# A change to a kernel

A Trainium2 kernel in raw Bass. Each change is traced through the code before it is run; then its result is given, and at the end why.

## The inputs

From the reference program:

~~~python
D_MODEL = 1024
BATCH = 1
SEQ = 1024
DEPTH = 1
DEC_BATCH = 8
DEC_SEQ = 8
PAST_LEN = 1024
PAGE_SIZE = 128
SB_HEADS = 8
SB_HEAD_DIM = 64
SB_WIDTH = SB_HEADS * SB_HEAD_DIM
SB_BLOCK = 128
SB_BIAS_INIT = -6.0
GLA_HEADS = 4
GLA_KEY_DIM = 64
GLA_VAL_DIM = 128
GLA_QK_WIDTH = GLA_HEADS * GLA_KEY_DIM
GLA_V_WIDTH = GLA_HEADS * GLA_VAL_DIM
GLA_GATE_RANK = 16
GLA_GATE_TEMP = 16.0
GLA_CHUNK = 16
MIX_WIDTH = SB_WIDTH + GLA_V_WIDTH
D_FF = 4 * D_MODEL
NORM_EPS = 1e-6
IN_SPLITS = (SB_WIDTH, SB_WIDTH, SB_WIDTH, GLA_QK_WIDTH, GLA_QK_WIDTH, GLA_V_WIDTH, GLA_V_WIDTH, GLA_GATE_RANK)
IN_WIDTH = 3 * SB_WIDTH + 2 * GLA_QK_WIDTH + 2 * GLA_V_WIDTH + GLA_GATE_RANK
kernel_name = "stickbreak_gla_hybrid_step"
_drawn_inputs = setup_inputs
def setup_inputs(seed: int = 0) -> dict:
    key = jax.random.key(seed)
    ks = jax.random.split(key, 24)
    n_pages = PAST_LEN // PAGE_SIZE
    n_used = DEC_BATCH * n_pages
    n_phys = n_used + max(1, n_used // 4)
    f32 = jnp.float32
    nrm = lambda k, s, sc: jax.random.normal(k, s, f32) * sc
    perm = jax.random.permutation(ks[7], n_phys)[:n_used].astype(jnp.int32)
    return {
        "x_prompt": nrm(ks[0], (BATCH, SEQ, D_MODEL), 1.0),
        "x_sample": nrm(ks[1], (DEC_BATCH, DEC_SEQ, D_MODEL), 1.0),
        "c_prompt": nrm(ks[2], (BATCH, D_MODEL), 1.0),
        "c_sample": nrm(ks[3], (DEC_BATCH, D_MODEL), 1.0),
        "cache_k": nrm(ks[4], (DEPTH, n_phys, PAGE_SIZE, SB_HEADS, SB_HEAD_DIM), 1.0),
        "cache_v": nrm(ks[5], (DEPTH, n_phys, PAGE_SIZE, SB_HEADS, SB_HEAD_DIM), 1.0),
        "state_gla": nrm(ks[6], (DEPTH, DEC_BATCH, GLA_HEADS, GLA_KEY_DIM, GLA_VAL_DIM), 0.3),
        "page_table": perm.reshape(DEC_BATCH, n_pages),
        "w_ada": nrm(ks[8], (DEPTH, D_MODEL, 6 * D_MODEL), 0.5 * D_MODEL ** -0.5),
        "b_ada": nrm(ks[9], (DEPTH, 6 * D_MODEL), 0.01),
        "g_mix": 1.0 + nrm(ks[10], (DEPTH, D_MODEL), 0.02),
        "w_in": nrm(ks[11], (DEPTH, D_MODEL, IN_WIDTH), D_MODEL ** -0.5),
        "b_sb": SB_BIAS_INIT + nrm(ks[20], (DEPTH, SB_HEADS), 0.5),
        "w_gla_gate": nrm(ks[12], (DEPTH, GLA_GATE_RANK, GLA_QK_WIDTH), GLA_GATE_RANK ** -0.5),
        "b_gla_gate": nrm(ks[13], (DEPTH, GLA_QK_WIDTH), 0.01),
        "g_gla_out": 1.0 + nrm(ks[14], (DEPTH, GLA_VAL_DIM), 0.02),
        "w_out": nrm(ks[15], (DEPTH, MIX_WIDTH, D_MODEL), MIX_WIDTH ** -0.5),
        "g_ffn": 1.0 + nrm(ks[16], (DEPTH, D_MODEL), 0.02),
        "w_up": nrm(ks[17], (DEPTH, D_MODEL, D_FF), D_MODEL ** -0.5),
        "w_down": nrm(ks[18], (DEPTH, D_FF, D_MODEL), D_FF ** -0.5),
        "g_final": 1.0 + nrm(ks[19], (D_MODEL,), 0.02),
    }
def setup_inputs(seed=0):
    import zlib
    import numpy as np
    out = dict(_drawn_inputs(seed))
    spreads = {}
    factors = {'cache_k': 3.261,
     'b_sb': 7.384,
     'b_gla_gate': 8.0,
     'g_gla_out': 26.539,
     'g_ffn': 6.151,
     'g_final': 7.956}
    for name, (base, spread) in spreads.items():
        noise = np.random.default_rng([zlib.crc32(name.encode()), seed]).standard_normal(out[name].shape)
        drawn = base * np.exp(spread * noise) if base else spread * noise
        out[name] = __import__('jax').numpy.asarray(drawn.astype(out[name].dtype))
    for name, factor in factors.items():
        out[name] = (out[name] * factor).astype(out[name].dtype)
    return out
~~~

## The kernel

This version passes the check below. Parts that the changes do not touch are left out, as marked.

~~~python
from contextlib import ExitStack, contextmanager
import concourse.bass as bass
from concourse import mybir
F32 = mybir.dt.float32
F32R = mybir.dt.float32r
BF16 = mybir.dt.bfloat16
ALU = mybir.AluOpType
ACT = mybir.ActivationFunctionType
P = 128
D = 1024
KD = D // P
TP = 1024
NSEQ, NEW = 8, 8
TS = NSEQ * NEW
T = TP + TS
NT = TP // P
# ... lines 17 to 20 left out
GH, GK, GV = 4, 64, 128
# ... lines 22 to 31 left out
SUB = 32
# ... lines 33 to 42 left out
class Program:
# ... lines 44 to 62 left out
    def sb(self, name, shape, dt=F32, ctx=None):
        made = (ctx or self.ctx).enter_context(self.nc.sbuf_tensor(name, shape, dt))
        size = 1
        for n in shape[1:]:
            size *= n
        self.offsets[name] = self.nc.sbuf_base - 4 * size
# ... lines 69 to 71 left out
    def over(self, name, size, dt, tensor, at=0):
        offset = self.offsets[self.names[id(tensor)]] + 4 * at
        return self.nc.alloc_sbuf_tensor_at(name, [P, size], dt, offset=offset)[:]
    def sem(self, name):
        return self.nc.alloc_semaphore(name=name)
    @contextmanager
    def part(self):
        before = self.nc.snapshot_sems()
# ... lines 80 to 84 left out
def seq_row(a, n=NSEQ, w=NEW):
    return a.rearrange("p (s o) -> p s o", o=1).to_broadcast([P, n, w])
# ... lines 87 to 91 left out
class Panels:
# ... lines 93 to 104 left out
    def first_lo(self, pool):
        pool.wait_ge(self.hi_done, 1)
        pool.tensor_tensor(self.lo[0][:], self.raw[0][:], self.hi[0][:], ALU.subtract).then_inc(self.lo_done, 1)
# ... lines 108 to 118 left out
def add_bias(dve, g, bank, c0, tile, n):
    bias = g.vecT[:, VEC_B + tile:VEC_B + tile + n].rearrange("p (m o) -> p m o", o=1).to_broadcast([P, n, NMOD])
    src = bank[:, c0:c0 + n * NMOD].rearrange("p (m r) -> p m r", m=n)
    return dve.tensor_tensor(g.modT[:, tile:tile + n, :], src, bias, ALU.add)
def scale_gain(dve, g, mul, part, at):
    gain = g.vecT[:, at:at + KD].rearrange("p (k o) -> p k o", o=1).to_broadcast([P, KD, NMOD])
    return dve.scalar_tensor_tensor(out=mul[:], in0=g.modT[:, part * KD:(part + 1) * KD, :], scalar=1.0, in1=gain,
                                    op0=ALU.add, op1=ALU.mult)
class FirstNorm:
# ... lines 128 to 179 left out
    def normed(self, dve, i):
        n = P if i < 8 else TS
        dve.wait_ge(self.s_rstd, self.at(i))
        dve.tensor_scalar(self.x[i][0:n], self.x[i][0:n], self.ss[0:n, i:i + 1], None, ALU.mult).then_inc(self.s_xn, 1)
# ... lines 184 to 211 left out
    def low(self, dve, u):
# ... lines 213 to 220 left out
        if self.on_dve(u):
            at_least(dve, self.s_lo, u - 2)
            dve.tensor_scalar(t, self.bank(u)[:, 0:w], g.mul1[:, k, 0:1], g.mod(SH1, k), ALU.mult, ALU.add).then_inc(self.s_td, 1)
# ... lines 224 to 226 left out
        dve.tensor_tensor(g.op_lo[:, k, cols], t, g.op_hi[:, k, cols], ALU.subtract).then_inc(self.s_lo, 1)
    def samples(self, dve, u):
        g = self.g
        rows = lambda a: a.rearrange("p k (s o) -> p k s o", o=1).to_broadcast([P, KD, NSEQ, NEW])
# ... lines 231 to 234 left out
        dve.tensor_tensor(seqs, self.bank(u).rearrange("p (k s t) -> p k s t", k=KD, s=NSEQ), rows(g.mul1[:, :, 1:NMOD]),
                          ALU.mult).then_inc(self.s_dt, 1)
# ... lines 237 to 241 left out
        dve.tensor_tensor(lo, xsn, hi, ALU.subtract).then_inc(self.s_lo, 1)
def stage_start(g, w_in, n1):
    nc, io = g.nc, g.io
    NCH = 2 * D // 512
    with ExitStack() as ctx:
# ... lines 247 to 270 left out
        with nc.Block() as block:
# ... lines 272 to 326 left out
            def _(dve):
# ... lines 328 to 336 left out
                dve.tensor_tensor(g.cT[:, :, 0:NMOD], cx[:], spare[:], ALU.mult).then_inc(s_silu, 1)
# ... lines 338 to 389 left out
def stage_project_in(g, w, hT_hi, hT_lo, n1, vst):
# ... lines 391 to 395 left out
    N9 = NT + 1
# ... lines 397 to 400 left out
    groups += [(p, tt, 0) for p in range(V0, NP) for tt in range(N9)]
# ... lines 402 to 406 left out
    GATE_AT = NF + N9
# ... lines 408 to 411 left out
    with ExitStack() as ctx:
        stg = [g.sb(f"in_stage{i}", [P, T], ctx=ctx) for i in range(4)]
        knat = g.sb("in_k", [P, N9, SB], ctx=ctx)
# ... lines 415 to 417 left out
        nx, bc = (free[:, i * 2 * T:(i + 1) * 2 * T].rearrange("p (m t) -> p m t", m=2) for i in range(2))
# ... lines 419 to 438 left out
        with nc.Block() as block:
            @block.sync
            def _(sp):
# ... lines 442 to 444 left out
                def store_tokens(dst_p, dst_s, src, stored=s_vo):
                    sp.dma_start(dst_p.rearrange("(n p) c -> p n c", p=P), src[:, 0:NT, :]).then_inc(stored, 16)
                    sp.dma_start(dst_s, src[0:TS, NT, :]).then_inc(stored, 16)
                sp.dma_start(wg[:], io["w_gla_gate"][0]).then_inc(s_wg, 16)
                for p in range(NP):
# ... lines 450 to 456 left out
                    if p == V0:
                        sp.wait_ge(s_kc[0], NU // 2)
                        sp.wait_ge(s_kc[1], NU // 2)
                        sp.dma_start(io["k_prompt"].rearrange("l b (n p) h d -> p (l b n) (h d)", p=P), knat[:, 0:NT, :]).then_inc(s_ko, 16)
                        sp.dma_start(io["k_sample"].rearrange("l s t h d -> (l s t) (h d)"), knat[0:TS, NT, :]).then_inc(s_ko, 16)
# ... lines 462 to 469 left out
                sp.dma_start(g.logdecay, bc).then_inc(s_go, 16)
# ... lines 471 to 478 left out
            def _(pool):
                for p in range(1, NP):
# ... lines 481 to 489 left out
                    pool.tensor_tensor(w.lo[p % 2][:, :, 0:n], w.raw[p % 2][:, :, 0:n], w.hi[p % 2][:, :, 0:n],
                                       ALU.subtract).then_inc(w.lo_done, 1)
            @block.tensor
            def _(pe):
# ... lines 494 to 496 left out
                def turn(u):
# ... lines 498 to 502 left out
                    for i in range(4 * b, min(4 * b + 4, N9)):
                        m = P if i < NT else TS
                        last = pe.transpose(g.bank[NB + u % 2][0:m, (i - 4 * b) * P:(i - 4 * b + 1) * P], stg[f % 4][:, i * P:i * P + m], g.ident[:])
                    last.then_inc(s_kt, 1)
                for j, (p, m, c) in enumerate(groups):
# ... lines 508 to 513 left out
                    for k in range(KD):
# ... lines 515 to 523 left out
                        else:
                            n = P if m < NT else TS
# ... lines 526 to 545 left out
            def evacuate(eng, copy, mine):
                def k_turn(u):
# ... lines 548 to 553 left out
                    else:
                        copy(knat[0:TS, NT, c0:c0 + P], src[0:TS, 0:P]).then_inc(s_kc[mine], 1)
                def group(j):
# ... lines 557 to 567 left out
                    else:
                        n = P if m < NT else TS
# ... lines 570 to 572 left out
            def in_order(mine, group, k_turn, extra, unit, stats, gate):
                for j in range(len(groups)):
                    extra(j)
                    gate(j - GATE_AT)
# ... lines 577 to 586 left out
            def _(dve):
# ... lines 588 to 591 left out
                def gate(u):
                    if u == -1:
                        dve.tensor_scalar(negb[:], g.vecT[:, 16:18], -1.0, None, ALU.mult).then_inc(s_gd, 1)
                    if u == 10:
                        dve.wait_ge(s_ga, 9)
                        dve.scalar_tensor_tensor(out=flat(nx), in0=flat(nx), scalar=0.0, in1=flat(bc), op0=ALU.max,
                                                 op1=ALU.add).then_inc(s_gd, 1)
                    if u in (12, 14):
                        m = (u - 12) // 2
                        dve.wait_ge(s_rs, 3)
                        dve.wait_ge(s_gd, 2)
                        dve.tensor_tensor_scan(bc[:, m, :], reset[:], nx[:, m, :], 0.0, ALU.mult, ALU.add).then_inc(s_gd, 1)
                in_order(1, group, k_turn, lambda j: None, lambda u: n1.low(dve, u), lambda i: n1.normed(dve, i), gate)
            @block.scalar
            def _(act):
# ... lines 607 to 620 left out
                def gate(u):
                    if 0 <= u - 1 < len(GATES):
                        m, c = GATES[u - 1]
                        t0, tw = CHUNKS[c]
                        if u == 1:
                            act.wait_ge(s_ko, 32)
                            act.wait_ge(s_gd, 1)
                        act.wait_ge(s_gp, u)
                        act.activation(nx[:, m, t0:t0 + tw], g.bank[NB + (u - 1) % 2][:, 0:tw], ACT.Identity, scale=-1.0,
                                       bias=negb[:, m:m + 1]).then_inc(s_ga, 1)
                    if u == 7:
                        act.wait_ge(s_ga, 6)
                        act.activation(bc, nx, ACT.Abs).then_inc(s_ga, 1)
                    if u == 8:
                        act.wait_ge(s_ga, 7)
                        act.activation(bc, bc, ACT.Exp, scale=-1.0).then_inc(s_ga, 1)
                    if u == 9:
                        act.wait_ge(s_ga, 8)
                        act.activation(bc, bc, ACT.Ln, bias=1.0).then_inc(s_ga, 1)
                in_order(0, group, k_turn, split, lambda u: n1.high(act, u), lambda i: n1.stats(act, i), gate)
    return s_vl
class PairOperands:
# ... lines 643 to 660 left out
    def streamed(self, ctx):
# ... lines 662 to 666 left out
        self.v = sb("pa_v", [P, NT, SB])
        self.bias = sb("pa_bias_rows", [P, HEADS, P], F32R)
    def load_bias(self, sp):
        sp.dma_start(self.b[:], self.g.io["b_sb"].to_broadcast([P, HEADS])).then_inc(self.s_b, 16)
# ... lines 671 to 673 left out
    def load_values(self, sp):
        v = self.g.io["v_prompt"].rearrange("l b (n p) h d -> p (l b n) (h d)", p=P)
        for half in (slice(4, NT), slice(0, 4)):
            sp.dma_start(self.v[:, half, :], v[:, half, :]).then_inc(self.s_v, 16)
    def scale(self, pool, p, slot):
        pool.wait_ge(self.loaded[slot], 32 * (p // 2 + 1))
        pool.tensor_scalar(self.q[slot][:], self.q[slot][:], HD ** -0.5, 0.0, ALU.mult, ALU.add).then_inc(self.scaled, 1)
# ... lines 681 to 696 left out
    def bias_rows(self, dve):
# ... lines 698 to 700 left out
        dve.tensor_tensor(self.b[:], self.b[:], self.b_hi[:].bitcast(F32), ALU.subtract).then_inc(self.s_bd, 1)
        dve.wait_ge(self.s_bd, 2)
        dve.wait_ge(self.s_bz, 1)
        for r, src in ((0, self.b_hi[:].bitcast(F32)), (32, self.b[:]), (64, self.b_hi[:].bitcast(F32)), (96, self.b[:])):
            row = src[r:r + 1].rearrange("p (h o) -> p h o", o=1).to_broadcast([1, HEADS, P])
            dve.tensor_copy(self.bias[r:r + 1], row).then_inc(self.s_bd, 1)
def stage_project_gla_and_sample_attention(g, prompt, s_vl):
# ... lines 708 to 712 left out
    with ExitStack() as ctx:
# ... lines 714 to 785 left out
        with nc.Block() as block:
            @block.sync
            def _(sp):
                sp.dma_start(table[:], io["page_table"].rearrange("s (o n) -> o (s n)", o=1)).then_inc(s_tab, 16)
                sp.dma_start(raw[0][:], w_in[:, TILES[0]:TILES[0] + P].rearrange("(k p) c -> p k c", p=P)).then_inc(s_raw[0], 16)
                sp.dma_start(bsb[:], io["b_sb"].to_broadcast([33, HEADS])).then_inc(s_bsb, 16)
# ... lines 792 to 819 left out
            def _(pool):
# ... lines 821 to 841 left out
                def low(i):
                    pool.wait_ge(s_hi, i + 1)
                    pool.tensor_tensor(wlo[i % 2][:], raw[i % 2][:], whi[i % 2][:], ALU.subtract).then_inc(s_lo, 1)
# ... lines 845 to 1022 left out
            def _(dve):
                dve.wait_ge(s_hi, 1)
                dve.tensor_tensor(wlo[0][:], raw[0][:], whi[0][:], ALU.subtract).then_inc(s_lo, 1)
                dve.wait_ge(s_bsb, 16)
                dve.wait_ge(s_c, 7)
                b = bsb[:].rearrange("o (j h q) -> o j h q", j=1, q=1).to_broadcast([33, NPAGE, HEADS, NEW])
# ... lines 1029 to 1031 left out
                dve.tensor_tensor(brow[32:33], b[32:33], brow[32:33], ALU.subtract).then_inc(s_cd, 1)
# ... lines 1033 to 1037 left out
                for h in range(2):
                    rows = slice(h * HD, (h + 1) * HD)
                    src = qnew[rows].rearrange("k p (s q) -> k p s q", s=NSEQ)
                    dve.tensor_scalar(qbd[rows, :, :, h * NEW:(h + 1) * NEW].rearrange("k s p q -> k p s q"), src, HD ** -0.5, None,
                                      ALU.mult).then_inc(s_cd, 1)
# ... lines 1043 to 1058 left out
                def sums(s):
# ... lines 1060 to 1068 left out
                    dve.tensor_tensor(a[:], Z, later[:], ALU.subtract).then_inc(s_x, 1)
# ... lines 1070 to 1102 left out
def stage_prompt_attention(g, ops):
# ... lines 1104 to 1130 left out
    with ExitStack() as ctx:
# ... lines 1132 to 1160 left out
        with g.nc.Block() as block:
# ... lines 1162 to 1281 left out
            def _(dve):
                def softplus(u, h):
# ... lines 1284 to 1294 left out
                    dve.tensor_tensor(ring(sl, NS, u, h), a, ring(sh, NS, u, h), ALU.subtract).then_inc(s_sl, inc)
                def carry_lo(u):
# ... lines 1297 to 1301 left out
                    dve.tensor_tensor(later[m % 2][rows, x:512], C[rows, x:512], later[m % 2][rows, x:512],
                                      ALU.subtract).then_inc(s_e, 1)
                def output(u):
# ... lines 1305 to 1309 left out
                    dve.tensor_tensor(g.op_lo[:, p, cols], O, g.op_hi[:, p, cols], ALU.subtract).then_inc(s_ol, 1)
# ... lines 1311 to 1314 left out
                dve.tensor_tensor(g.op_lo[:, 0:4, TP:T], samples, g.op_hi[:, 0:4, TP:T], ALU.subtract).then_inc(s_so, 1)
# ... lines 1316 to 1326 left out
def stage_gla(g, first, s_first):
    nc, io = g.nc, g.io
    NSUB = P // SUB
    MID = SUB // 2 - 1
    QS = GK ** -0.5
    HALF = slice(0, GK), slice(GK, P)
    with ExitStack() as ctx:
# ... lines 1334 to 1336 left out
        rg = [sb(f"gl_r{i}", [P, GH, P]) for i in range(3)]
        sr2 = sb("gl_silu", [P, 2, GH, P])
        sr = [sr2[:, i] for i in range(2)]
# ... lines 1340 to 1342 left out
        bc = sb("gl_bc", [P, 2, T])
# ... lines 1344 to 1348 left out
        dec = sb("gl_dec", [P, 2, NT + NSEQ])
        ki = [sb(f"gl_ki{i}", [P, 2, NSUB, P]) for i in range(2)]
# ... lines 1351 to 1354 left out
        on = [on2[:, i] for i in range(2)]
        fin2 = sb("gl_fin", [P, 2, GH, P])
        fin = [fin2[:, i] for i in range(2)]
        sq = sb("gl_sq", [P, GH, GV])
        rs = sb("gl_rstd", [P, NT + 1, GH])
        tri = sb("gl_tri", [P, P])
        rowm = sb("gl_rowmask", [TS, NSEQ])
        spare = sb("gl_sample_operands", [P, 2, 1024])
        qm = spare[:, 0].rearrange("k (m s t) -> k m s t", m=2, s=NSEQ)
        colm = spare[:, 1, 0:512].rearrange("k (s t) -> k s t", s=NSEQ)
        kinv = spare[:, 1, 512:640].rearrange("k (m t) -> k m t", m=2)
        qs = spare[:, 1, 640:896].rearrange("k (m h t) -> k m h t", m=2, h=2)
        tri8 = spare[0:TS, 1, 896:960]
        kem = [sb("gl_kem0", [TS, 2 * P]), g.sample_o[0:TS].rearrange("k p s q -> k (p s q)")]
        own = [first[:, 4 * i:4 * i + 4, :] for i in range(2)]
        wa = own + [t[:].rearrange("p a h t -> p (a h t)").rearrange("p (k c) -> p k c", k=4) for t in (pt2, on2, fin2, sr2)]
        wa += [spare[:, i].rearrange("p (k c) -> p k c", k=4) for i in range(2)]
        arow = [sb(f"ada2_rows{i}", [P, 512]) for i in range(2)]
        st = sb("gl_state", [P, GH, GV])
        s0 = sb("gl_s0", [P, NSEQ, GH, GV])
        NADA = 4 * D // 512
        SLOT = [2, 3, 4, 5, 0, 1, 3, 4] + [t % 2 + 3 * (t & 2) for t in range(8, 4 * NADA)]
        BEFORE = [max([u for u in range(t) if SLOT[u] == SLOT[t]], default=-1) for t in range(4 * NADA)]
        s_wa = [g.sem(f"ada2_w{i}_loaded") for i in range(len(wa))]
        s_am = g.sem("ada2_quarter_summed")
        s_ar = g.sem("ada2_rows_copied")
        s_at = g.sem("ada2_rows_transposed")
        s_ae = g.sem("ada2_mod_done")
        s_gin = g.sem("gl_gate_inputs_loaded")
        s_k = g.sem("gl_k_loaded")
        s_q = g.sem("gl_q_loaded")
        s_r = [g.sem(f"gl_r{i}_loaded") for i in range(3)]
        s_s0 = g.sem("gl_s0_loaded")
        s_c = g.sem("gl_constants")
        s_z = g.sem("gl_zeroed")
        s_a = g.sem("gl_act_pre")
        s_d = g.sem("gl_dve_pre")
        s_E = g.sem("gl_ki_exp")
        s_D = g.sem("gl_ki_diff")
        s_ki = g.sem("gl_ki_done")
        s_kt = g.sem("gl_kend_transposed")
        s_kn = g.sem("gl_kn_copied")
        s_sc = g.sem("gl_scored")
        s_cl = g.sem("gl_clamped")
        s_pt = g.sem("gl_masked")
        s_oo = g.sem("gl_o")
        s_ds = g.sem("gl_ds")
        s_st = g.sem("gl_state_updated")
        s_sq = g.sem("gl_squares")
        s_rl = g.sem("gl_rstd_ln")
        s_rs = g.sem("gl_rstd_done")
        s_on = g.sem("gl_on_done")
        s_ot = g.sem("gl_on_transposed")
        s_fin = g.sem("gl_fin_done")
        s_fh = g.sem("gl_fin_hi")
        s_fl = g.sem("gl_fin_lo")
        s_out = g.sem("gl_stored")
        s_v = [g.sem(f"gl_v{i}_loaded") for i in range(3)]
        s_vs = g.sem("gl_v_sample_loaded")
        s_eb = g.sem("gl_exp_bc")
        s_qd = g.sem("gl_qdec_done")
        s_se = g.sem("gl_silu_act")
        s_sd = g.sem("gl_silu_exponent")
        s_sm = g.sem("gl_silu_done")
        s_km = g.sem("gl_kem_done")
        s_x = g.sem("gl_sample_dve")
        s_xp = g.sem("gl_sample_pe")
        KT, SC, OB, DS, OT, XP = g.bank[0], g.bank[1:3], g.bank[3:5], g.bank[5], g.bank[6], g.bank[0][:, 2 * P:4 * P]
        ADA = [g.bank[b] for b in (7, 6, 7, 7, 7, 7, 7, 7)]
        N9 = NT + 1
        def tile(i):
            return slice(i * P, i * P + (P if i < NT else TS))
        def nth(n):
            return NT if n == 0 else n - 1
        def size(n):
            return TS if n == 0 else P
        with nc.Block() as block:
            @block.sync
            def _(sp):
                sp.dma_start(bc[:], g.logdecay).then_inc(s_gin, 16)
# ... lines 1435 to 1441 left out
                def load_r(n):
                    if n >= 3:
                        sp.wait_ge(s_fin, n - 2)
                    sp.dma_start(rg[n % 3][:, :, 0:size(n)],
# ... lines 1446 to 1457 left out
                sp.dma_start(vs[:], g.vgnat[tile(NT)]).then_inc(s_vs, 16)
# ... lines 1459 to 1472 left out
                for n in range(N9):
# ... lines 1474 to 1476 left out
                    if n + 2 < NT:
# ... lines 1478 to 1481 left out
                    if 3 <= n + 2 < N9:
                        load_r(n + 2)
                sp.wait_ge(s_am, 4 * NADA)
                sp.dma_start(first[:], io["w_out"][0][:, 0:PANEL].rearrange("(k p) c -> p k c", p=P)).then_inc(s_first, 16)
                sp.wait_ge(s_st, 4 * NT)
                outp = io["state_prompt"][0, 0].rearrange("(m h) k v -> h m k v", h=2)
                for h in range(2):
                    for m in range(2):
                        sp.dma_start(outp[h, m], st[HALF[h], 2 * m + h, :]).then_inc(s_out, 16)
                sp.wait_ge(s_x, 1 + 4 * NSEQ)
                outs = io["state_sample"][0].rearrange("s (m h) k v -> h m k s v", h=2)
                for h in range(2):
                    for m in range(2):
                        sp.dma_start(outs[h, m], s0[HALF[h], :, 2 * m + h, :]).then_inc(s_out, 16)
            @block.gpsimd
            def _(pool):
                pool.memset(s0[:], 0.0).then_inc(s_z, 1)
                pool.memset(st[:], 0.0).then_inc(s_z, 1)
                pool.memset(qi[0][:], 0.0).then_inc(s_z, 1)
                pool.memset(qi[1][:], 0.0).then_inc(s_z, 1)
                pool.memset(qs[:], 0.0).then_inc(s_z, 1)
                pool.memset(tri[:], 1.0).then_inc(s_c, 1)
                pool.memset(tri8[:], 1.0).then_inc(s_c, 1)
                pool.memset(rowm[:], 1.0).then_inc(s_c, 1)
                pool.memset(colm[:], 1.0).then_inc(s_c, 1)
                pool.wait_ge(s_c, 4)
                def keep(out, pattern, base, mult):
                    pool.affine_select(out=out, in_=out, compare_op=ALU.is_ge, fill=0.0, base=base,
                                       pattern=pattern, channel_multiplier=mult).then_inc(s_c, 1)
                keep(tri[:], [[1, P]], 0, -1)
                t8 = tri8.rearrange("k (s q) -> k s q", s=NSEQ)
                keep(t8, [[NEW, NSEQ], [1, NEW]], 0, -1)
                keep(rowm[:], [[-NEW, NSEQ]], 0, 1)
                keep(colm[:], [[-NEW, NSEQ], [1, TS]], 0, 0)
                pool.wait_ge(s_c, 8)
# ... lines 1517 to 1527 stand in the diff
                    act.wait_ge(s_am, 4 * i + 4)
                    at_least(act, s_at, i - 1)
                    act.copy(arow[i % 2][:], ADA[i]).then_inc(s_ar, 1)
                act.wait_ge(s_gin, 16)
                act.activation(dec[:, :, 0:NT], bc[:, :, P - 1:TP:P], ACT.Exp, scale=-GATE)
                act.activation(dec[:, :, NT:], bc[:, :, TP + NEW - 1:T:NEW], ACT.Exp, scale=-GATE).then_inc(s_a, 1)
                act.wait_ge(s_d, 2)
                act.activation(kend[:], kend[:], ACT.Exp, scale=GATE).then_inc(s_a, 1)
                act.wait_ge(s_d, 4)
                act.activation(nx[:, :, 0:TP], nx[:, :, 0:TP], ACT.Exp, scale=-GATE).then_inc(s_a, 1)
                act.activation(kinv[:], bc[:, :, TP:T], ACT.Exp, scale=GATE).then_inc(s_a, 1)
                act.activation(nx[:, :, TP:T], bc[:, :, TP:T], ACT.Exp, scale=-GATE).then_inc(s_a, 1)
                def key_exps(i):
                    if i >= 2:
                        act.wait_ge(s_qd, 3 * (i - 1))
                    act.activation(eb[i % 2][:], bc[:, :, tile(i)], ACT.Exp, scale=-GATE).then_inc(s_eb, 1)
                    for m in range(2):
                        act.wait_ge(s_D, 2 * i + m + 1)
                        act.activation(ki[i % 2][:, m], ki[i % 2][:, m], ACT.Exp, scale=GATE).then_inc(s_E, 1)
                def copy_kn(n):
                    act.wait_ge(s_kt, n + 1)
                    at_least(act, s_ds, n - 2)
                    to = kn[nth(n) % 2] if n else kns
                    act.copy(to[:], KT[0:size(n), 0:2 * P]).then_inc(s_kn, 1)
                def norms(i):
                    rows = size(i)
                    act.wait_ge(s_oo, i + 1)
                    for h in range(GH):
                        act.activation(sq[0:rows, h], OB[i % 2][0:rows, h * GV:(h + 1) * GV], ACT.Square,
                                       accum_out=rs[0:rows, i, h:h + 1]).then_inc(s_sq, 1)
                    act.wait_ge(s_sq, GH * (i + 1))
                    act.activation(rs[0:rows, i], rs[0:rows, i], ACT.Ln, scale=1.0 / GV, bias=g.eps[0:rows, :]).then_inc(s_rl, 1)
                    act.wait_ge(s_rl, i + 1)
                    act.activation(rs[0:rows, i], rs[0:rows, i], ACT.Exp, scale=-0.5).then_inc(s_rs, 1)
                def gate_ln(i):
                    x = sr[i % 2][:, :, 0:size(i)]
                    act.wait_ge(s_r[i % 3], 16 * (i // 3 + 1))
                    if i >= 2:
                        act.wait_ge(s_fin, i - 1)
                    act.activation(x, rg[i % 3][:, :, 0:x.shape[2]], ACT.Abs).then_inc(s_se, 1)
                    act.wait_ge(s_se, 4 * i + 1)
                    act.activation(x, x, ACT.Exp, scale=-1.0).then_inc(s_se, 1)
                    act.wait_ge(s_se, 4 * i + 2)
                    act.activation(x, x, ACT.Ln, bias=1.0).then_inc(s_se, 1)
                def gate_exp(i):
                    x = sr[i % 2][:, :, 0:size(i)]
                    act.wait_ge(s_sd, i + 1)
                    act.activation(x, x, ACT.Exp).then_inc(s_se, 1)
                def fin_hi(n):
                    act.wait_ge(s_fin, n + 1)
                    act.copy(g.op_hi[:, GH:2 * GH, tile(nth(n))], fin[n % 2][:, :, 0:size(n)]).then_inc(s_fh, 1)
                key_exps(0)
                ada_rows(0)
                copy_kn(0)
                for n in range(N9):
                    gate_ln(n)
                    norms(n)
                    if n + 1 < NT:
                        key_exps(n + 1)
                    if n + 1 < N9:
# ... lines 1588 to 1593 left out
                fin_hi(N9 - 1)
            @block.vector
            def _(dve):
                nd = [0]
                def pre(ins):
                    nd[0] += 1
                    ins.then_inc(s_d, 1)
                dve.wait_ge(s_gin, 16)
                for n, w, t0 in ((NT, P, 0), (NSEQ, NEW, TP)):
                    b = bc[:, :, t0:t0 + n * w].rearrange("k m (n w) -> k m n w", w=w)
                    pre(dve.tensor_tensor(kend[:, :, t0:t0 + n * w].rearrange("k m (n w) -> k m n w", w=w), b,
                                          b[:, :, :, w - 1:w].to_broadcast([P, 2, n, w]), ALU.subtract))
                dve.wait_ge(s_q, 16)
                dve.wait_ge(s_k, 16)
                for m in range(2):
                    b = bc[:, m, 0:TP].rearrange("k (n w) -> k n w", w=SUB)
                    pre(dve.tensor_tensor(nx[:, m, 0:TP].rearrange("k (n w) -> k n w", w=SUB), b,
                                          b[:, :, MID:MID + 1].to_broadcast([P, TP // SUB, SUB]), ALU.subtract))
                def ada_mod(i):
                    dve.wait_ge(s_at, i + 1)
                    add_bias(dve, g, ADA[i], 0, 2 * KD + 4 * i, 4).then_inc(s_ae, 1)
                dve.wait_ge(s_a, 2)
                pre(dve.tensor_tensor(kend[:], kend[:], k[:], ALU.mult))
                dve.wait_ge(s_a, 5)
                dve.wait_ge(s_z, 5)
                pre(dve.scalar_tensor_tensor(out=kinv[:], in0=kinv[:], scalar=BIG, in1=k[:, :, TP:T], op0=ALU.min, op1=ALU.mult))
                for h in range(2):
                    pre(dve.scalar_tensor_tensor(out=qs[HALF[h], :, h, :], in0=nx[HALF[h], :, TP:T], scalar=QS,
                                                 in1=q[HALF[h], :, TP:T], op0=ALU.mult, op1=ALU.mult))
                dve.wait_ge(s_d, 8)
                dve.scalar_tensor_tensor(out=nx[:, :, TP:T], in0=nx[:, :, TP:T], scalar=QS, in1=q[:, :, TP:T],
                                         op0=ALU.mult, op1=ALU.mult).then_inc(s_x, 1)
                dve.wait_ge(s_x, 1)
                dve.wait_ge(s_c, 11)
                for m in range(2):
                    pre(dve.tensor_tensor(qm[:, m], nx[:, m, TP:T].rearrange("k (o t) -> k o t", o=1).to_broadcast([P, NSEQ, TS]),
                                          colm[:], ALU.mult))
# ... lines 1631 to 1638 stand in the diff
                def keys(i):
                    for m in range(2):
                        dve.wait_ge(s_E, 2 * i + m + 1)
                        dve.scalar_tensor_tensor(out=ki[i % 2][:, m], in0=ki[i % 2][:, m], scalar=BIG,
                                                 in1=k[:, m:m + 1, tile(i)].to_broadcast([P, NSUB, P]),
                                                 op0=ALU.min, op1=ALU.mult).then_inc(s_ki, 1)
                    if i >= 2:
                        dve.wait_ge(s_oo, i)
                    dve.wait_ge(s_eb, i + 1)
                    dve.scalar_tensor_tensor(out=qdec[i % 2][:], in0=eb[i % 2][:], scalar=QS, in1=q[:, :, tile(i)],
                                             op0=ALU.mult, op1=ALU.mult).then_inc(s_qd, 1)
                    for h in range(2):
                        dve.scalar_tensor_tensor(out=qi[i % 2][HALF[h], :, h, :], in0=nx[HALF[h], :, tile(i)], scalar=QS,
                                                 in1=q[HALF[h], :, tile(i)], op0=ALU.mult, op1=ALU.mult).then_inc(s_qd, 1)
                def scores(i):
                    rows = size(i)
                    s = SC[i % 2][0:rows].rearrange("k (h t) -> k h t", h=GH)[:, :, 0:rows]
                    p = pt[i % 2][0:rows, :, 0:rows]
                    dve.wait_ge(s_sc, i + 1)
                    if i >= 2:
                        dve.wait_ge(s_oo, i - 1)
                    dve.tensor_scalar(p, s, BIG, -BIG, ALU.min, ALU.max).then_inc(s_cl, 1)
                    dve.wait_ge(s_cl, i + 1)
                    mask = (tri[:] if i else tri8).rearrange("k (o t) -> k o t", o=1).to_broadcast([rows, GH, rows])
                    dve.tensor_tensor(p, p, mask, ALU.mult).then_inc(s_pt, 1)
                def normed(i):
                    rows = size(i)
                    dve.wait_ge(s_rs, i + 1)
                    if i == 0:
                        dve.wait_ge(s_am, 8)
                    if i >= 2:
                        dve.wait_ge(s_ot, i - 1)
                    dve.tensor_tensor(on[i % 2][0:rows], OB[i % 2][0:rows].rearrange("t (h v) -> t h v", h=GH),
                                      rs[0:rows, i].rearrange("t (h o) -> t h o", o=1).to_broadcast([rows, GH, GV]),
                                      ALU.mult).then_inc(s_on, 1)
                def gate_exponent(i):
                    w = size(i)
                    x = sr[i % 2][:, :, 0:w]
                    dve.wait_ge(s_se, 4 * i + 3)
                    dve.scalar_tensor_tensor(out=x, in0=rg[i % 3][:, :, 0:w], scalar=0.0, in1=x, op0=ALU.min,
                                             op1=ALU.subtract).then_inc(s_sd, 1)
                def gated(i):
                    w = size(i)
                    dve.wait_ge(s_ot, i + 1)
# ... lines 1683 to 1690 stand in the diff
                                             op1=ALU.mult).then_inc(s_fin, 1)
                def state(i):
                    dve.wait_ge(s_ds, i + 1)
                    at_least(dve, s_st, 4 * i)
                    for h in range(GH):
                        r = HALF[h % 2]
                        dve.scalar_tensor_tensor(out=st[r, h, :], in0=st[r, h, :], scalar=dec[r, h // 2, i:i + 1],
                                                 in1=DS[r, h * GV:(h + 1) * GV], op0=ALU.mult, op1=ALU.add).then_inc(s_st, 1)
                def mask_keys(q_):
                    at_least(dve, s_xp, q_ - 1)
                    dve.wait_ge(s_kn, 1)
                    dve.tensor_scalar(kem[q_ % 2][:, :], kns[:], rowm[:, q_:q_ + 1], None, ALU.mult).then_inc(s_km, 1)
                def sample_state(q_):
                    dve.wait_ge(s_xp, q_ + 1)
                    for h in range(GH):
                        r = HALF[h % 2]
                        c0 = h // 2 * GV
                        dve.scalar_tensor_tensor(out=s0[r, q_, h, :], in0=s0[r, q_, h, :], scalar=dec[r, h // 2, NT + q_:NT + q_ + 1],
                                                 in1=XP[r, c0:c0 + GV], op0=ALU.mult, op1=ALU.add).then_inc(s_x, 1)
                key_distances(0)
                for n in range(N9 + 1):
                    if n > 1:
                        state(n - 2)
                    if n < N9:
                        scores(n)
                    if n > 1:
                        sample_state(n - 2)
                    if n > 0:
                        normed(n - 1)
                    if n == 1:
# ... lines 1721 to 1728 stand in the diff
                        ada_mod(0)
                    elif n + 1 < NADA:
                        ada_mod(n + 1)
                    if n == NADA - 2:
                        scale_gain(dve, g, g.mul2, SC2, KD)
                    if 1 <= n <= NSEQ:
                        mask_keys(n - 1)
                    if n > 0:
                        gated(n - 1)
            @block.tensor
            def _(pe):
                def turn_keys(n):
                    rows = size(n)
                    if n > 0:
                        pe.wait_ge(s_kn, n)
                    for m in range(2):
                        last = pe.transpose(KT[0:rows, m * P:(m + 1) * P], kend[:, m, tile(nth(n))], g.ident[:])
                    last.then_inc(s_kt, 1)
                def score(n):
                    at_least(pe, s_pt, n - 1)
                    if n > 0:
                        i = nth(n)
                        pe.wait_ge(s_qd, 3 * i + 3)
                        out = SC[n % 2][:].rearrange("k (m h t) -> k m h t", m=2, h=2)
                        for m in range(2):
                            for b in range(NSUB):
                                c = slice(b * SUB, (b + 1) * SUB)
                                last = pe.matmul(out[:, m, :, c], ki[i % 2][:, m, b, :], qi[i % 2][:, m, :, c],
                                                 start=True, stop=True)
                    else:
                        out = SC[0][0:TS].rearrange("k (m h t) -> k m h t", m=2, h=2)
                        for m in range(2):
                            last = pe.matmul(out[:, m, :, 0:TS], kinv[:, m, :], qs[:, m], start=True, stop=True)
                    last.then_inc(s_sc, 1)
                def output(n):
                    rows, i = size(n), nth(n)
# ... lines 1765 to 1799 left out
                def turn_out(n):
                    rows = size(n)
# ... lines 1802 to 1816 left out
                def sample_outer(q_):
                    pe.wait_ge(s_km, q_ + 1)
                    pe.wait_ge(s_x, 1 + 4 * q_)
                    pe.wait_ge(s_kn, min(q_ + 3, N9))
# ... lines 1821 to 1834 left out
                for n in range(N9):
# ... lines 1836 to 1842 left out
                    if 0 < n < NT:
# ... lines 1844 to 1855 left out
                turn_out(NT)
    return s_out
class SecondNorm:
# ... lines 1859 to 1880 left out
    def normed(self, dve, j):
# ... lines 1882 to 1889 left out
        if j % 2:
            dve.scalar_tensor_tensor(out=self.xn[j % 4][:, 0:w], in0=g.x1T[:, k, cols], scalar=g.mul2[:, k, 0:1],
                                     in1=self.rb[:, cols], op0=ALU.mult, op1=ALU.mult).then_inc(self.s_xn, 1)
        else:
            dve.tensor_tensor(self.xn[j % 4][:, 0:w], g.x1T[:, k, cols], self.rb[:, cols], ALU.mult).then_inc(self.s_xn, 1)
# ... lines 1895 to 1905 left out
    def low_dve(self, dve, j):
# ... lines 1907 to 1909 left out
        dve.scalar_tensor_tensor(out=g.op_lo[:, k, cols], in0=self.xn[j % 4][:, 0:w], scalar=g.mod(SH2, k),
                                 in1=g.op_hi[:, k, cols], op0=ALU.add, op1=ALU.subtract).then_inc(self.s_lod, 1)
    def low_pool(self, pool, j):
# ... lines 1913 to 1915 left out
        pool.tensor_tensor(g.op_lo[:, k, cols], self.mod[j // 2 % 2][:, 0:w], g.op_hi[:, k, cols], ALU.subtract).then_inc(self.s_lop, 1)
    def samples(self, dve, xsn):
        g = self.g
        rows = lambda a: a.rearrange("p k (s o) -> p k s o", o=1).to_broadcast([P, KD, NSEQ, NEW])
        seqs = xsn.rearrange("p k (s t) -> p k s t", s=NSEQ)
        hi, lo = g.op_hi[:, :, TP:T], g.op_lo[:, :, TP:T]
        rstd = self.rb[:, TP:T].rearrange("p (o t) -> p o t", o=1).to_broadcast([P, KD, TS])
        dve.wait_ge(self.s_rb, 3)
        dve.tensor_tensor(xsn, g.x1T[:, :, TP:T], rstd, ALU.mult).then_inc(self.s_sn, 1)
        dve.wait_ge(self.s_sn, 1)
        dve.tensor_tensor(seqs, seqs, rows(g.mul2[:, :, 1:NMOD]), ALU.mult).then_inc(self.s_sn, 1)
# ... lines 1927 to 1931 left out
        dve.tensor_tensor(lo, xsn, hi, ALU.subtract).then_inc(self.s_sn, 1)
# ... lines 1933 to 1937 left out
def stage_project_out_and_norm(g, w, w_mlp, n2, s_states):
# ... lines 1939 to 1945 left out
    with ExitStack() as ctx:
# ... lines 1947 to 1965 left out
        with nc.Block() as block:
# ... lines 1967 to 1984 left out
            def _(pool):
                def lo(l):
                    pool.wait_ge(w.hi_done, l + 1)
                    pool.tensor_tensor(w.lo[l % 2][:], w.raw[l % 2][:], w.hi[l % 2][:], ALU.subtract).then_inc(w.lo_done, 1)
# ... lines 1989 to 2037 left out
            def _(dve):
                w.first_lo(dve)
                for j, (c, kc) in enumerate(groups):
# ... lines 2041 to 2045 left out
                    if c == 2:
                        t = tmp[kc % 2]
                        dve.tensor_tensor(by_seq(t[:]), by_seq(b[:, pw:tw]), seq_row(g.modT[:, GA1 * KD + kc, 1:NMOD]), ALU.mult).then_inc(s_tm, 1)
# ... lines 2049 to 2051 left out
                    dve.scalar_tensor_tensor(out=out, in0=b[:, 0:pw], scalar=g.mod(GA1, kc), in1=out, op0=ALU.mult,
# ... lines 2053 to 2059 left out
            def _(pe):
                def turn(j):
# ... lines 2062 to 2065 left out
                    for i in range(3):
                        m = P if 3 * c + i < NT else TS
# ... lines 2068 to 2111 left out
def stage_mlp_and_final(g, w, h_hi, h_lo, n2):
# ... lines 2113 to 2126 left out
    with ExitStack() as ctx:
# ... lines 2128 to 2178 left out
        N9 = NT + 1
# ... lines 2180 to 2182 left out
        ss = g.sb("fin_ss", [P, N9, 2], ctx=ctx)
        rs = g.sb("fin_rstd", [P, N9], ctx=ctx)
# ... lines 2185 to 2195 left out
        def fin_bank(t, half):
            return g.bank[half if t == NT else 4 + 2 * (t % 2) + half]
        def fin_rows(t):
            return P if t < NT else TS
# ... lines 2200 to 2239 left out
        def split_lo(eng, i, done):
# ... lines 2241 to 2244 left out
            eng.tensor_tensor(lo, src, hi.bitcast(F32), ALU.subtract).then_inc(done, 1)
        with nc.Block() as block:
            @block.sync
            def _(sp):
# ... lines 2249 to 2294 left out
                for i in range(3, NI + 1):
# ... lines 2296 to 2306 left out
                    if i == NI - 2:
# ... lines 2308 to 2311 left out
                        sp.dma_start(gain, io["g_final"].rearrange("(o d) -> o d", o=1).to_broadcast([P, D])).then_inc(s_g, 16)
                for t in range(N9):
                    n = fin_rows(t)
                    sp.wait_ge(s_y, 2 * t + 2)
                    sp.dma_start(yp[t * P:(t + 1) * P] if t < NT else ys, y[t % 3][0:n]).then_inc(s_out[t % 3], 16)
# ... lines 2317 to 2319 left out
            def _(pool):
                def quadrant(a, k, t):
                    return a[:, k, t * NH:(t + 1) * NH]
                def token_sums(p):
# ... lines 2324 to 2327 left out
                    for x, q in enumerate(SUMMED):
# ... lines 2329 to 2332 left out
                        pool.tensor_tensor(ts[:, nth % NTS], quadrant(aq[p % 2], k0, t0), quadrant(aq[p % 2], k1, t1),
                                           ALU.add if sign > 0 else ALU.subtract).then_inc(s_tm, 1)
# ... lines 2335 to 2337 left out
                def t_lo(i):
                    pool.wait_ge(s_thi, i + 1)
                    pool.tensor_tensor(T_LO[i % 3][:, 0:rows_of(i)], four(T_RAW[i % 3])[:, 0:rows_of(i)], T_HI[i % 3].bitcast(F32)[:, 0:rows_of(i)],
                                       ALU.subtract).then_inc(s_tlo, 1)
# ... lines 2342 to 2344 left out
                for p in range(NPAIR - 1):
                    pool.wait_ge(w.hi_done, p + 2)
                    pool.tensor_tensor(w.lo[(p + 1) % 2][:], w.raw[(p + 1) % 2][:], w.hi[(p + 1) % 2][:], ALU.subtract).then_inc(w.lo_done, 1)
# ... lines 2348 to 2429 left out
            def _(dve):
# ... lines 2431 to 2437 left out
                dve.tensor_scalar(nga[:], g.modT[:, GA2 * KD:(GA2 + 1) * KD, 0:1].rearrange("p k o -> p (k o)"), -1.0, None,
                                  ALU.mult).then_inc(s_cz, 1)
                def weight_sum(i):
# ... lines 2441 to 2447 left out
                    dve.tensor_tensor(s_view(S_RAW[i % 2], i), q[h0, k0][:, 0:pairs(i)], q[h1, k1][:, 0:pairs(i)],
                                      ALU.add if sign > 0 else ALU.subtract).then_inc(s_sum, 1)
# ... lines 2450 to 2452 left out
                def evacuate(i, k):
# ... lines 2454 to 2457 left out
                    for half, t, sign in product(i)[4]:
# ... lines 2459 to 2463 left out
                        gate = g.mod(GA2, kc) if sign > 0 else nga[:, kc:kc + 1]
                        dve.scalar_tensor_tensor(out=out, in0=bank[:, 0:pw], scalar=gate, in1=out, op0=ALU.mult,
                                                 op1=ALU.add).then_inc(s_ad, 1)
                        done += 1
                        if pw < NQ:
                            at_least(dve, s_ad, done - 2)
                            c = csamp[:, kc, :]
                            dve.tensor_tensor(c, c, bank[:, pw:NQ], ALU.add if sign > 0 else ALU.subtract).then_inc(s_ad, 1)
                            done += 1
                def add(n, kc, c, b):
# ... lines 2474 to 2479 left out
                    dve.scalar_tensor_tensor(out=out, in0=b[:, 0:pw], scalar=g.mod(GA2, kc), in1=out, op0=ALU.mult,
                                             op1=ALU.add).then_inc(s_dn, 1)
                def add_samples():
                    rows = g.modT[:, GA2 * KD:(GA2 + 1) * KD, 1:NMOD].rearrange("p k (s o) -> p k s o", o=1).to_broadcast([P, KD, NSEQ, NEW])
                    by_rows = csamp[:].rearrange("p k (s t) -> p k s t", s=NSEQ)
                    dve.wait_ge(s_sa, KD)
                    dve.tensor_tensor(by_rows, by_rows, rows, ALU.mult).then_inc(s_sa, 1)
# ... lines 2487 to 2492 left out
                def scaled(t):
# ... lines 2494 to 2497 left out
                    for half in range(2):
                        cols = slice(half * 512, half * 512 + 512)
                        dve.scalar_tensor_tensor(out=y[t % 3][0:n, cols], in0=fin_bank(t, half)[0:n], scalar=rs[0:n, t:t + 1],
                                                 in1=gain[0:n, cols], op0=ALU.mult, op1=ALU.mult).then_inc(s_y, 1)
                for p in range(NPAIR):
# ... lines 2503 to 2507 left out
                    for i, m, c in up_groups(p):
                        t0, tw = CHUNKS[c]
                        dve.wait_ge(s_re, i + 1)
                        dve.tensor_tensor(aq[p % 2][:, m, t0:t0 + tw], r[i % 3][:, 0:tw], r[i % 3][:, 0:tw], ALU.mult).then_inc(s_sq, 1)
# ... lines 2512 to 2602 left out
def build(nc, io):
    with ExitStack() as ctx:
# ... lines 2605 to 2607 left out
        with ExitStack() as c:
            ops = PairOperands(g, c)
            with g.part():
                with ExitStack() as early:
                    w_in = Panels(g, early, "in")
                    v = [g.sb(f"in_v{i}", [P, NT + 1, SB], ctx=early) for i in range(2)]
# ... lines 2614 to 2653 left out
~~~

## The check

Each version is built for the chip and then run in the instruction-level simulator with its race detector on. The run must end, and the outputs must be finite and agree with the reference within bounds. A version can fail by a data race, a semaphore race, a deadlock, NaN or inf, wrong values, a read of memory that it has not written, or a refusal by the build. The simulator fills memory that was never written with NaN and refuses most reads of bytes that still belong to an earlier tile. The race detector takes semaphore waits and drains, with what follows from them, as order. Queue order serves between TensorE's matmuls and transposes, except in the row-tile case below; on another engine it does not order a compute instruction's write after an earlier compute instruction's read, whatever the distance. It also counts as data races, when nothing orders them, two engines on one PSUM bank and 32-partition quadrant, reads included; two matmuls from different row tiles of one tiling mode into one bank and quadrant; and two Pool instructions in which different Q7 cores both read or both write the same 16 partitions, the cores being counted from each operand's start partition. A wait on an engine's compute instruction covers its earlier compute instructions. Most reads of SBUF or PSUM bytes last written under another tensor's name are refused, padding included.

## Change 1, to the kernel above

~~~diff
--- before.py
+++ after.py
@@ -1517,11 +1517,31 @@
                 keep(t8, [[-NEW, NSEQ], [0, NEW]], 0, 1)
                 keep(rowm[:], [[NEW, NSEQ]], NEW - 1, -1)
                 keep(colm[:], [[NEW, NSEQ], [-1, TS]], NEW - 1, 0)
-                for n in range(N9):
+                def fin_lo(n):
                     cols = tile(nth(n))
                     pool.wait_ge(s_fh, n + 1)
                     pool.tensor_tensor(g.op_lo[:, GH:2 * GH, cols], fin[n % 2][:, :, 0:size(n)],
                                        g.op_hi[:, GH:2 * GH, cols], ALU.subtract).then_inc(s_fl, 1)
+                def key_distances(i):
+                    b = bc[:, :, tile(i)]
+                    mid = b.rearrange("k m (n w) -> k m n w", w=SUB)[:, :, :, MID:MID + 1]
+                    if i >= 2:
+                        pool.wait_ge(s_sc, i)
+                    for m in range(2):
+                        pool.tensor_tensor(ki[i % 2][:, m], b[:, m:m + 1, :].to_broadcast([P, NSUB, P]),
+                                           mid[:, m].to_broadcast([P, NSUB, P]), ALU.subtract).then_inc(s_D, 1)
+                def gate(i):
+                    x = sr[i % 2][:, :, 0:size(i)]
+                    pool.wait_ge(s_se, 4 * i + 4)
+                    pool.tensor_tensor(x, x, rg[i % 3][:, :, 0:size(i)], ALU.mult).then_inc(s_sm, 1)
+                for n in range(N9 + 1):
+                    if 1 <= n < NT - 1:
+                        key_distances(n + 1)
+                    if n > 1:
+                        fin_lo(n - 2)
+                    if n > 0:
+                        gate(n - 1)
+                fin_lo(N9 - 1)
             @block.scalar
             def _(act):
                 def ada_rows(i):
@@ -1631,8 +1651,6 @@
                 def key_distances(i):
                     b = bc[:, :, tile(i)]
                     mid = b.rearrange("k m (n w) -> k m n w", w=SUB)[:, :, :, MID:MID + 1]
-                    if i >= 2:
-                        dve.wait_ge(s_sc, i)
                     for m in range(2):
                         dve.tensor_tensor(ki[i % 2][:, m], b[:, m:m + 1, :].to_broadcast([P, NSUB, P]),
                                           mid[:, m].to_broadcast([P, NSUB, P]), ALU.subtract).then_inc(s_D, 1)
@@ -1683,8 +1701,6 @@
                     if i >= 2:
                         dve.wait_ge(s_fl, i - 1)
                     x = sr[i % 2][:, :, 0:w]
-                    dve.wait_ge(s_se, 4 * i + 4)
-                    dve.tensor_tensor(x, x, rg[i % 3][:, :, 0:w], ALU.mult).then_inc(s_sm, 1)
                     dve.wait_ge(s_sm, i + 1)
                     dve.scalar_tensor_tensor(out=fin[i % 2][:, :, 0:w], in0=OT[:].rearrange("v (h t) -> v h t", h=GH)[:, :, 0:w],
                                              scalar=g.vecT[:, 18:19], in1=x, op0=ALU.mult,
@@ -1721,8 +1737,8 @@
                         ada_mod(1)
                     if n < NT:
                         keys(n)
-                    if n + 1 < NT:
-                        key_distances(n + 1)
+                    if n == 0:
+                        key_distances(1)
                     if n < N9:
                         gate_exponent(n)
                     if n == 0:
~~~

### Trace

1. The hunks in order.
 - Pool: the loop over `fin_lo` becomes a function. New are `key_distances(i)` (reads `bc`, writes `ki[i % 2]`, increments `s_D`, waits on `s_sc`) and `gate(i)` (`sr[i % 2]` times `rg[i % 3]`, waits on `s_se`, increments `s_sm`), with a new loop over `N9 + 1`.
 - DVE `key_distances`: the `s_sc` wait goes.
 - DVE `gated`: the `s_se` wait and the multiply go; the `s_sm` wait stays.
 - DVE loop: only `key_distances(1)` remains, at n = 0, beside the `key_distances(0)` before the loop.

2. Trip counts, with NT = 8 and N9 = 9. DVE makes distances 0 and 1. Pool's `if 1 <= n < NT - 1` gives n = 1..6, hence distances 2..7. `gate(n - 1)` runs for n = 1..9, giving 0..8. `fin_lo(n - 2)` runs for n = 2..9, giving 0..7, and the final call gives 8. Every item is made once. `s_D` ends at 4 + 12 = 16, and ACT's last wait, for i = 7 and m = 1, is `2 * 7 + 2` = 16. The counts close.

3. Are the new Pool instructions legal? `ki`, `bc`, `sr` and `rg` come from SBUF; none is a PSUM bank. The Trainium skill forbids GpSimd access to PSUM, and the PSUM operand `OT` stays on DVE. All the operands start at partition 0 and span 128 partitions, so each Q7 core keeps to the same 16. The multiply is in place, element by element. Nothing is refused on this ground.

4. `sr` and `rg` in `gate(i)`. For i = 0, `pool.wait_ge(s_se, 4)` is met by `gate_exp(0)`, which itself waited `s_sd` >= 1, after DVE wrote the exponent; so the Pool write follows all earlier accesses. DVE then waits `s_sm` >= 1 before reading x. For i = 2 the buffer `sr[0]` is rewritten by `gate_ln(2)` after `s_fin` >= 1, and `s_fin` 1 follows `s_sm` 1. The DMA into `rg[0]` by `load_r(3)` waits `s_fin` >= 1, so Pool's read of it has ended too. The rows were loaded before `gate_ln(0)`, whose `s_r` wait is carried to Pool through `s_se`. Removing the DVE `s_se` wait loses nothing, since Pool made that wait before `s_sm`. Closed.

5. `ki` reuse by Pool. `key_distances(2)` writes `ki[0]` after `s_sc` >= 2. The first `s_sc` is the sample score and the second is `score(1)`, tile 0, which reads `ki[0]`. It waited `s_qd` >= 3, after `keys(0)`, so the ACT and DVE accesses are ordered as well. `bc` arrives by DMA under `s_gin`, which Pool never waits on, but DVE did before `keys(0)`; that order follows through `s_qd` and `s_sc`. The middle trip i = 4 waits `s_sc` >= 4, that is `score(3)`, tile 2. The last, i = 7, waits `s_sc` >= 7, `score(6)`, tile 5. The data closes.

6. Can Pool's new queue order deadlock? Pool's trip 3 is `key_distances(4)` (needs `score(3)`), `fin_lo(1)`, `gate(2)`. `score(3)` needs `keys(2)` from DVE trip 2, which needs `key_exps(2)` on ACT, which needs `s_D` 6 from Pool's trip 1. DVE `gated(2)` waits `s_fl` >= 1, from `fin_lo(0)` in Pool's trip 2, plus `s_sm` 3 from trip 3. DVE itself passes `scores(3)`, with `s_sc` >= 4, before that, so `score(3)` does not depend on `gated(2)`. `fin_lo(1)` needs `fin_hi(1)`, which follows `gated(1)` in DVE trip 2. At the end, `gate(8)` precedes `fin_lo(8)`, which needs `gated(8)`. No cycle appears in the printed lines; the ACT lines that place `gate_exp` and `fin_hi` in the loop are left out.

7. `fin` and `s_fl`: `gated(2)` rewrites `fin[0]` after `s_fl` >= 1, which is `fin_lo(0)`. Only Pool increments `s_fl`, in order, and only Pool increments `s_sm`. Both counts have a single producer.

8. `s_D` now has two producers. Is DVE's part, values 1 to 4, always finished before Pool's first increment? DVE at n = 0 runs `keys(0)` and then `if n == 0: key_distances(1)`, which supplies the third and fourth increments. Pool's first distance is i = 2, behind only `pool.wait_ge(s_sc, i)` = 2. Its earlier waits, up to `s_c` >= 8, concern its own constants.

9. What does `s_sc` >= 2 carry? `score(1)` shows `at_least(pe, s_pt, 0)` and `pe.wait_ge(s_qd, 3 * i + 3)` with i = 0, hence 3. The third `s_qd` is the last instruction of `keys(0)`, which stands in front of `key_distances(1)` on DVE. A wait on a compute instruction covers earlier compute instructions of that engine, not later ones. So `score(1)` may end while the two DVE subtractions of distance 1 are still to run.

10. The consequence is that Pool may take `s_D` from 2 to 3 and 4 before DVE does. ACT's `key_exps(1)` waits `s_D` >= 3 for m = 0 and >= 4 for m = 1, and Pool's writes to `ki[0]` can meet either wait. ACT would then exponentiate `ki[1]`, which DVE may not yet have written. The count does not tell the two producers apart. Before the change DVE alone raised `s_D`, in order, so the question did not arise.

11. Does another path order DVE's distance 1 before Pool's distance 2? Pool's `gate(0)` depends on ACT but comes after `key_distances(2)` in Pool's queue. On DVE, `gate_exponent(0)` and `ada_mod(0)` follow distance 1, and DVE's own `scores(1)` follows those, but that constrains DVE, not PE. A PE wait on `s_ae` >= 1 before `score(1)` would close it. The PE loop head and the adaptive matmuls are left out, so this cannot be settled there. `turn_keys(1)` needs only `s_kn` >= 1, from `copy_kn(0)`, in front of ACT's loop and of `key_exps(1)`. No printed line supplies the order.

12. Later trips: from i = 2 on Pool alone increments, in order, so only the handover from DVE to Pool is exposed, at `s_D` values 3 to 6.

13. Weighing: buffer reuse, legality and trip counts close, and no deadlock shows. The one open fault is the handover of `s_D` at distances 1 and 2, where waits at 3 and 4 can be met by either engine's increments. The stale read of `ki[1]` is the possible consequence and ranks below the semaphore itself. The forecast is a semaphore race on `s_D`, with doubt only for an unprinted PE wait before `score(1)`.

Verdict before the run: it fails with a semaphore race (chance of passing: 33 in 100).

### Result

The version failed with a semaphore race.

~~~text
SemaphoreRace: Activation (I-9243) waits for semaphore $133 gl_ki_diff >= 3, which can be met by DVE (I-9523) (incremented it to 3) and also by Pool (I-9153) (incremented it to 5), Pool (I-9154) (incremented it to 6): on hardware the wait may pass after either.
~~~

## Trying a fix

Steps 8 to 10 found it: the Activation wait for `gl_ki_diff` >= 3 is in `key_exps(1)`; DVE's 3 is distance 1, Pool's 5 and 6 are distance 2. Pool must wait for all four DVE increments before its first, at the handover, i = 2.

~~~diff
--- before.py
+++ after.py
@@ -1528,4 +1528,6 @@
                     if i >= 2:
                         pool.wait_ge(s_sc, i)
+                    if i == 2:
+                        pool.wait_ge(s_D, 4)
                     for m in range(2):
                         pool.tensor_tensor(ki[i % 2][:, m], b[:, m:m + 1, :].to_broadcast([P, NSUB, P]),
~~~

Pool's increments 5 to 16 now follow DVE's 1 to 4, so every `s_D` wait counts increments that precede all uncounted ones. No count changes. DVE issues distance 1 after `keys(0)` in trip 0, before `gated(0)` needs Pool, so the new wait closes no cycle in printed lines. The remaining risk is the left-out order of `gate_exp` and `fin_hi` on ACT, or a fault the first one hid; both look small. Chance of passing: 91 in 100.

The patched version passed the check.

The run confirms that `pool.wait_ge(s_D, 4)` at i = 2 removes the race and causes no deadlock in the simulator; the patched version was not run on a chip. It cures the fault. It gives up only the overlap of Pool's distance 2 with DVE's distance 1. By the code, calling `key_distances(1)` ahead of `keys(0)` on DVE would also order the handover, through `s_qd` and `s_sc`; no run tested that.

## Why change 1 failed

The rule is the message's: one engine's increments must not be able to meet a wait in place of another's. Increments that a wait did not count are safe when they are ordered after the wait, or after the increments that it counted; Pool's were ordered after neither. Before the change DVE alone incremented `s_D`, in its own order.

A chip is exposed too: by the code, ACT could exponentiate `ki[1]` before DVE has written it. That schedule needs a late DVE, and was not run.

The trace in hindsight. The forecast was right. Step 8 decided it by asking whether DVE's four increments precede Pool's first; steps 9 and 10 then bound `score(1)` to `keys(0)` only and named the waits at 3 and 4. Step 11 rested on the left-out PE loop lines; the message settles that doubt, since the detector found no order. Step 6 left the placing of `gate_exp` and `fin_hi` open; the patched version keeps the order of Pool's work and ends, so no deadlock lay there.

To carry over. When part of a producer's work moves to a second engine, check whether both still raise one counting semaphore; if so, check for each wait on it that every increment the wait does not count is ordered after the wait, or after the increments that it counts. An order after some earlier instruction of the first engine is not enough. Here one wait that puts all of the first engine's increments before the second's first was sufficient.
